# A change to a kernel

A Trainium2 kernel in raw Bass. Each change is traced through the code before it is run; then its result is given, and at the end why.

## The inputs

From the reference program:

~~~python
D_MODEL = 1024
BATCH = 1
SEQ = 512
DEPTH = 4
N_MIXERS = 3
N_A_LAYERS = (DEPTH + 2) // 3
N_B_LAYERS = (DEPTH + 1) // 3
N_C_LAYERS = DEPTH // 3
NORM_EPS = 1e-6
NEG_BIG = -1e30
LB_FLOOR = 1e-30
A_WIDTH = D_MODEL
A_HEAD_DIM = 128
A_HEADS = A_WIDTH // A_HEAD_DIM
A_CHUNK = 64
B_HEAD_DIM = 64
B_HEADS = D_MODEL // B_HEAD_DIM
B_WIDTH = B_HEADS * B_HEAD_DIM
DILATED_GROUPS = ((128, 1), (512, 4), (2048, 16))
B_N_GROUPS = len(DILATED_GROUPS)
ALIBI_MAX_EXP = 8.0
C_WIDTH = D_MODEL
C_CHUNK = 128
C_GROUPS = 8
C_GROUP_DIM = C_WIDTH // C_GROUPS
kernel_name = 'hybrid_hgrn2_dilated_gmlp'
_drawn_inputs = setup_inputs
def setup_inputs(seed: int = 0) -> dict:
    key = jax.random.key(seed)
    ks = jax.random.split(key, 16)
    nrm = jax.random.normal
    f32 = jnp.float32
    return {
        'x': nrm(ks[0], (BATCH, SEQ, D_MODEL), f32),
        'norm_w': 1.0 + 0.02 * nrm(ks[1], (DEPTH, D_MODEL), f32),
        'a_w_in': nrm(ks[2], (N_A_LAYERS, D_MODEL, 4 * A_WIDTH), f32) * D_MODEL ** -0.5,
        'a_lower_bounds': 0.1 * nrm(ks[3], (N_A_LAYERS, A_WIDTH), f32),
        'a_o_norm_w': 1.0 + 0.02 * nrm(ks[4], (N_A_LAYERS, A_HEAD_DIM), f32),
        'a_w_out': nrm(ks[5], (N_A_LAYERS, A_WIDTH, D_MODEL), f32) * A_WIDTH ** -0.5,
        'b_w_in': nrm(ks[6], (N_B_LAYERS, D_MODEL, (3 * B_N_GROUPS + 1) * B_WIDTH), f32) * D_MODEL ** -0.5,
        'b_q_norm_w': 1.0 + 0.02 * nrm(ks[7], (N_B_LAYERS, B_N_GROUPS, B_HEAD_DIM), f32),
        'b_k_norm_w': 1.0 + 0.02 * nrm(ks[8], (N_B_LAYERS, B_N_GROUPS, B_HEAD_DIM), f32),
        'b_w_out': nrm(ks[9], (N_B_LAYERS, B_WIDTH, D_MODEL), f32) * B_WIDTH ** -0.5,
        'c_w_in': nrm(ks[10], (N_C_LAYERS, D_MODEL, 3 * C_WIDTH), f32) * D_MODEL ** -0.5,
        'c_v_norm_w': 1.0 + 0.02 * nrm(ks[11], (N_C_LAYERS, C_WIDTH), f32),
        'c_v_norm_b': 0.02 * nrm(ks[12], (N_C_LAYERS, C_WIDTH), f32),
        'c_w_s': nrm(ks[13], (N_C_LAYERS, C_GROUPS, C_CHUNK, C_CHUNK), f32) * C_CHUNK ** -0.5,
        'c_b_s': 1.0 + 0.1 * nrm(ks[14], (N_C_LAYERS, C_GROUPS, C_CHUNK), f32),
        'c_w_out': nrm(ks[15], (N_C_LAYERS, C_WIDTH, D_MODEL), f32) * C_WIDTH ** -0.5,
    }
def setup_inputs(seed=0):
    import zlib
    import numpy as np
    out = dict(_drawn_inputs(seed))
    spreads = {}
    factors = {'a_lower_bounds': 8.0,
     'a_o_norm_w': 3.845,
     'b_q_norm_w': 8.0,
     'b_k_norm_w': 8.0,
     'c_v_norm_w': 8.0,
     'c_v_norm_b': 8.0}
    for name, (base, spread) in spreads.items():
        noise = np.random.default_rng([zlib.crc32(name.encode()), seed]).standard_normal(out[name].shape)
        drawn = base * np.exp(spread * noise) if base else spread * noise
        out[name] = __import__('jax').numpy.asarray(drawn.astype(out[name].dtype))
    for name, factor in factors.items():
        out[name] = (out[name] * factor).astype(out[name].dtype)
    return out
~~~

## The kernel

This version passes the check below. Parts that the changes do not touch are left out, as marked.

~~~python
from contextlib import ExitStack
import numpy as np
import concourse.bass as bass
from concourse import mybir
F32 = mybir.dt.float32
F32R = mybir.dt.float32r
U8 = mybir.dt.uint8
ALU = mybir.AluOpType
ACT = mybir.ActivationFunctionType
AX = mybir.AxisListType.X
P = 128
D = 1024
S = 512
KT = D // P
TT = S // P
HEADS = D // P
# ... lines 17 to 27 left out
WIDE = 4
NARROW = ((0, 0), (0, 1), (1, 0), (1, 1), (0, 2), (1, 2), (0, 3), (1, 3))
OUT_UNITS = WIDE + len(NARROW)
FINAL = tuple(WIDE + 1 + NARROW.index((1, t)) for t in range(4))
# ... lines 32 to 50 left out
LAYER_IN = (HEADS * A_CHUNKS, HEADS * B_CHUNKS, C_V_CHUNKS + C_UG_CHUNKS, HEADS * A_CHUNKS)
IN0 = [sum(LAYER_IN[:n]) + OUT_CHUNKS * n for n in range(4)]
OUT0 = [IN0[n] + LAYER_IN[n] for n in range(4)]
ACC_OF = (HEADS * A_CHUNKS, HEADS * B_BANKS, 4 * TT + C_UG_CHUNKS, HEADS * A_CHUNKS)
# ... lines 55 to 66 left out
    last = C_V_CHUNKS + C_UG_CHUNKS - 2
# ... lines 68 to 83 left out
    before = np.where(j >= i, j - i - P, MASKED)
# ... lines 85 to 93 left out
def build(nc, x, norm_w, a_w_in, a_lower_bounds, a_o_norm_w, a_w_out, b_w_in, b_q_norm_w, b_k_norm_w,
# ... lines 95 to 101 left out
    with ctx:
# ... lines 103 to 118 left out
        bound = sb("bound", [P, 5, 2, HEADS])
# ... lines 120 to 179 left out
        c_base, at = carve(at, HEADS, P)
        c_ones, at = carve(at, P)
        c_ws, at = carve(at, HEADS, P)
        c_wt, at = carve(at, HEADS, P)
        c_bs, at = carve(at, HEADS, P)
# ... lines 185 to 192 left out
        ps = [ctx.enter_context(nc.psum_tensor(f"ps{n}", [P, S], F32)) for n in (0, 1)]
        scores2 = ctx.enter_context(nc.psum_tensor("scores2", [P, 2 * S], F32))
        ps += [scores2[:, 0:S], scores2[:, S:2 * S]]
        ps += [ctx.enter_context(nc.psum_tensor(f"ps{n}", [P, S], F32)) for n in range(4, 8)]
        acc = ps[0:2]
        score = ps[2:4]
        turn = ps[4:6]
# ... lines 200 to 213 left out
        lo_done = sem("lo_done")
# ... lines 215 to 229 left out
        op_hi_set = sem("op_hi_set")
        op_lo_set = sem("op_lo_set")
        x_new = sem("x_new")
        out_ready = sem("out_ready")
# ... lines 234 to 288 left out
        w_copied = sem("w_copied")
# ... lines 290 to 295 left out
        mg_mul = sem("mg_mul")
# ... lines 297 to 332 left out
        def iterations(eng, body, peeled=0):
            body(0, 0, True, False, False)
            body(0, 1, True, True, False)
            with eng.Fori(1, HEADS // 2 - peeled) as j:
                body(j, 0, True, True, True)
                body(j, 1, True, True, True)
            for j in range(HEADS // 2 - peeled, HEADS // 2):
                body(j, 0, True, True, True)
                body(j, 1, True, True, True)
            body(HEADS // 2, 0, False, True, True)
            body(HEADS // 2, 1, False, False, True)
        def terms(a, b):
            return ((a[0], b[0]), (a[1], b[0]), (a[0], b[1]))
        def h_part(bufs, n, t, half):
            ks = slice(half * 4, half * 4 + 4)
            return bufs[1][:, t, ks] if n == 1 else bufs[0][:, ks, t * P:(t + 1) * P]
# ... lines 349 to 352 left out
            return buf[:].rearrange("p k (r a) -> p k r a", r=DIL[1])[:, :, :, 32 * t:32 * t + 32]
        def gathered(buf, t):
            return buf[:, t].rearrange("p k (r a) -> p k r a", r=DIL[1])
        def h_banks(n, t):
            if t == 1:
                return score
            if t == 2:
                return (obank, spare)
            return turn
        def keys_from(u):
            return P if u == 0 else 0
        def slot_half(bank, k):
            return bank[:, k * 2 * P:(k + 1) * 2 * P]
        def by_token(tokens):
            return tokens.rearrange("p (a r) -> p r a", r=DIL[1])
        def by_residue(bank):
            return bank[:].rearrange("p (r a) -> p r a", r=DIL[1])
        def tile_token(tokens):
            return tokens.rearrange("p (t a r) -> p t r a", t=TT, r=DIL[1])
        def tile_residue(tokens):
            return tokens.rearrange("p (r t a) -> p t r a", t=TT, r=DIL[1])
        def by_tile(bank):
# ... lines 375 to 380 stand in the diff
        def _(sp):
            def load(slot, src, n):
                if static(n):
                    if n >= RAW:
                        sp.wait_ge(lo_done, n - (RAW - 1))
                    sp.dma_start(raw[:, slot], src).then_inc(raw_landed[slot], 16)
                else:
                    split = sp.to_reg(n - (RAW - 1))
                    sp.dma_start(raw[:, slot], src).wait_op(lo_done, split, "sem-ge").then_inc(raw_landed[slot], 16)
            def load_columns(n0, w, cols):
                for c, col in enumerate(cols):
                    load((n0 + c) % RAW, columns(w, col), n0 + c)
            def load_layer(n, w, parts):
                per = len(parts)
                def body(j, par, proj, mix, end):
                    if proj:
                        for c, part in enumerate(parts):
                            if n == 0 and c < 2 and static(j) and j == 0 and par == 0:
                                continue
                            col = j * (2 * P) + (part * D + par * P)
                            if not static(col):
                                col = sp.snap(col)
# ... lines 403 to 409 left out
            for n in range(layers):
# ... lines 411 to 420 left out
                if n == 2:
# ... lines 422 to 424 left out
                    sp.dma_start(c_bs, c_b_s[0:1].to_broadcast([P, HEADS, P])).then_inc(s_cvec, 16)
                    load_columns(IN0[n], c_w_in[0], [D + c * P for c in range(C_V_CHUNKS)])
                    load_columns(IN0[n] + C_V_CHUNKS, c_w_in[0],
                                 [part * D + g * P for g in range(HEADS) for part in (0, 2)])
                load_columns(OUT0[n], w_out, [c * P for c in OUT_COLUMNS])
            for t in range(TT):
                for cols, units in ((slice(0, 768), FINAL[t] - 1), (slice(768, D), FINAL[t])) if t == TT - 1 else ((slice(0, D), FINAL[t]),):
                    sp.wait_ge(x_new, (layers - 1) * OUT_UNITS + units)
                    sp.dma_start(out[0, t * P:(t + 1) * P, cols], xt[:, t, cols]).then_inc(s_out, 16)
            sp.wait_ge(s_out, 16 * (TT + 1))
        @block.gpsimd
        def _(pool):
# ... lines 437 to 447 left out
            def layer_a(idx):
                H0 = HEADS * idx
# ... lines 450 to 474 left out
        def _(pe):
            def feature_step(bank, ring, k, tokens=slice(0, S)):
# ... lines 477 to 481 left out
            def token_step(bank, slots, k, t, tiled=False):
                if isinstance(slots, slice):
                    w = (w_hi[:, slots, k, :], w_lo[:, slots, k, :])
                else:
                    w = tuple(half[:, 0:2 * HALF].rearrange("p (h s) k c -> p h s k c", h=2)[:, :, 0:2, k, :]
                              for half in (w_hi, w_lo))
                if tiled:
                    h = (e_hi[:, t, k], e_lo[:, t, k])
                else:
                    h = (op_hi[:, k, t * P:(t + 1) * P], op_lo[:, k, t * P:(t + 1) * P])
                for p, (a, b) in enumerate(terms(h, w)):
                    last = nc.tensor.matmul(bank, a, b, start=(k == 0 and p == 0), stop=(k == KT - 1 and p == 2))
                return last
# ... lines 495 to 506 left out
                                                   xn[:, t % 2, kk * P:(kk + 1) * P], turned[:])
                    last.then_inc(xT_done, 1)
            def busy(count):
                for _ in range(count):
                    nc.tensor.matmul(acc[1][:, 0:P], zeros, zeros, start=True, stop=True)
            def spread_norm():
                for half in range(2):
                    nc.tensor.matmul((obank, spare)[half][:], ones_row, norm_row[:, half * S:(half + 1) * S],
                                     start=True, stop=True).then_inc(nrow_spread, 1)
            def opening():
                pe.wait_ge(zeros_set, 1)
                busy(4)
                pe.wait_ge(s_nrow, 16)
                spread_norm()
                transpose_x(0, 0)
                busy(2)
                transpose_x(0, 1)
                busy(9)
            def wide(n, k, tiles):
                pe.wait_ge(y_lo, KT * n + k + 1)
                if k == 0:
                    pe.wait_ge(lo_done, OUT0[n] + 4)
                for t in tiles:
# ... lines 530 to 544 stand in the diff
                if n:
                    transpose_x(n, 2)
                for c in range(2):
                    if n % 3 == 0:
                        pe.wait_ge(h_lo, 8 * n + 4)
                        if n:
                            pe.wait_ge(x_new, OUT_UNITS * n - 1 + c)
                        pe.wait_ge(lo_done, IN0[n] + c + 1)
                        for k in range(KT):
                            if n == 0 and c == 1 and k == KT // 2:
                                transpose_x(0, TT - 1)
                            feature_step(acc[c][:, 0:256], a_ring(0, c), k, slice(0, 256))
                    elif n == 2:
                        v_unit(n, 0, c)
                    else:
                        tile_unit(c, 0)
                    if c == 0:
                        transpose_x(n, 3 if n else 2)
                if n == 0:
                    pe.wait_ge(h_lo, 6)
                    pe.wait_ge(s_const, 16 * SMALL_CONSTANTS)
                    nc.tensor.transpose(spare[:, 0:40], vec_rows[:], ident[0:40, 0:40]).then_inc(s_vecT, 1)
                if n % 3 == 0:
                    pe.wait_ge(h_lo, 8 * n + 8)
            def tile_unit(t, part):
                cols = slice(part * 256, part * 256 + 256)
                pe.wait_ge(lo_done, IN0[1] + 2 + 2 * part)
                if part == 0:
                    pe.wait_ge(h_lo, 8 + 2 * t + 2)
                    pe.wait_ge(x_new, OUT_UNITS - 1 + t)
                for k in range(KT):
                    last = token_step(acc[t][:, cols], slice(part * HALF, part * HALF + 2), k, t, tiled=True)
                if part:
                    last.then_inc(acc_ready, 1)
            def v_unit(n, p, t):
                u = 4 * p + t
                bank = v_bank(u)
                if p == 0:
                    pe.wait_ge(lo_done, IN0[n] + 2)
                    pe.wait_ge(h_lo, 8 * n + 2 * t + 2)
                if u < 2:
                    pe.wait_ge(x_new, OUT_UNITS * n - 1 + u)
                elif u >= 4:
                    pe.wait_ge(gelu_done, u - 3)
                for k in range(KT):
                    last = token_step(bank, slice(p % 2 * HALF, p % 2 * HALF + 2), k, t)
                last.then_inc(acc_ready, 1)
            def layer_a(n, idx):
                H0 = HEADS * idx
                def body(j, par, proj, mix, end):
# ... lines 595 to 598 left out
                    def turn_v():
# ... lines 600 to 602 left out
                        for t in range(TT):
                            last = nc.tensor.transpose(turn[0][:, t * P:(t + 1) * P],
                                                       a_v[:, prev, t * P:(t + 1) * P], ident[:])
                        last.then_inc(vT_ready, 1)
                    def scores(g):
# ... lines 608 to 613 left out
                        cols, to = (slice(0, S), bank[:]) if g == 0 else (slice(S, S + 256), bank[:, 0:256])
                        nc.tensor.matmul(to, ones_sq, qk_hi[:, cols], start=True, stop=False)
                        last = nc.tensor.matmul(to, ones_sq, qk_lo[:, cols], start=False, stop=True)
                        last.then_inc(g_ready, 1)
                    def quad_scores(r):
# ... lines 619 to 622 left out
                        for t in range(TT):
                            tile = slice(t * P, (t + 1) * P)
# ... lines 625 to 636 left out
                    def states():
                        pe.wait_ge(kT_done, h + 1)
                        pe.wait_ge(vT_done, h + 1)
                        pe.wait_ge(sd_done, h * KEPT + KEPT)
                        for t in range(TT - 1):
                            last = nc.tensor.matmul(score[0][:, t * P:(t + 1) * P], a_kt[:, t], a_vt[:, t],
                                                    start=True, stop=True)
                        last.then_inc(kv_ready, 1)
# ... lines 645 to 656 left out
                    def turn_o():
# ... lines 658 to 660 left out
                        for t in range(TT):
                            last = nc.tensor.transpose(turn[1][:, t * P:(t + 1) * P], a_on[:, t], ident[:])
# ... lines 663 to 673 left out
                    last_proj = static(i) and i == HEADS - 1
                    def gate_bank(*ks):
                        for k in ks:
                            if k == 0:
                                pe.wait_ge(lo_done, chunk(IN0[n], len(A_PARTS), HEADS // 2 - 1, 1, 3) + 1)
                                pe.wait_ge(q_done, H0 + HEADS)
                            last = feature_step(acc[1][:], a_last_ring(1, 3), k)
# ... lines 681 to 684 left out
                    def first_tile(*ks):
                        for k in ks:
# ... lines 687 to 689 left out
                    def third_tile(*ks):
                        for k in ks:
                            wide(n, k, (2,))
                    def last_tile(*ks):
                        for k in ks:
                            if k == 0:
                                pe.wait_ge(sd_done, h * KEPT + KEPT)
                            wide(n, k, (3,))
                    def second_tile(*ks):
                        for k in ks:
                            if k == 0:
                                pe.wait_ge(gate_done, h + 1)
                            wide(n, k, (1,))
                    def second_half(*ks):
                        for k in ks:
                            wide(n, k, (2, 3))
                    if mix and not proj:
                        scores(0)
                        scores(1)
                        turn_v()
                        gate_bank(3, 4)
                        quad_scores(0)
                        gate_bank(5, 6, 7)
                        quad_scores(1)
                        first_tile(0, 1)
                        second_tile(0, 1)
                        first_tile(2)
                        second_tile(2)
                        first_tile(3)
                        second_tile(3)
                        quad_scores(2)
                        first_tile(4)
                        second_tile(4)
# ... lines 723 to 731 stand in the diff
                        second_tile(6)
                        second_half(3, 4)
                        return
                    steps = {}
                    if mix:
                        for g in range(2):
                            steps[g] = [lambda g=g: scores(g)]
                        steps[1].append(turn_v)
                        for r, at in ((0, 4), (1, 11), (2, 17)):
                            steps[at] = [lambda r=r: quad_scores(r)]
                        steps[21] = [turn_k]
                        steps[23] = [states]
                        steps[27] = [values]
                    if last_proj:
                        for k in range(3):
                            steps[24 + k] = [lambda k=k: gate_bank(k)]
                    if end:
                        steps.setdefault(3, []).append(turn_o)
                    if end and not mix:
                        for k in (KT - 3, KT - 2):
                            steps[3].append(lambda k=k: wide(n, k, (2, 3)))
                    for ks in range(len(A_PARTS) * KT):
                        c, k = divmod(ks, KT)
                        if proj and static(i) and i == 0 and c < 2:
                            last = feature_step(acc[c][:, 256:S], a_ring(par, c), k, slice(256, S))
                            if k == KT - 1:
                                last.then_inc(acc_ready, 1)
                        elif proj and not (last_proj and c == 3):
                            if k == 0:
                                pe.wait_ge(lo_done, chunk(IN0[n], len(A_PARTS), j, par, c) + 1)
                                bank_free(c)
                            last = feature_step(acc[c % 2][:], a_ring(par, c), k)
                            if k == KT - 1:
                                last.then_inc(acc_ready, 1)
                        for step in steps.get(ks, ()):
                            step()
                iterations(pe, body, peeled=1)
            def layer_b(n):
                def body(j, par, proj, mix, end):
# ... lines 771 to 774 left out
                    def turn_qk(b, h=h, later=later):
# ... lines 776 to 782 left out
                        elif later:
                            pe.wait_ge((w_copied, w_diff)[b], h)
                        for t in range(TT):
                            of = b_raw[:, g * 4 + t, part * P:(part + 1) * P] if b < 6 else b_vf[:, t * P:(t + 1) * P]
                            last = nc.tensor.transpose(turn[b % 2][:, t * P:(t + 1) * P], of, ident[:])
                        last.then_inc(qkT_ready, 1)
                    def scores(w):
# ... lines 790 to 794 left out
                        for k in range(2):
                            u = 2 * w + k
                            t = u % TT
                            tile = slice(t * P, (t + 1) * P)
                            for g in (1, 2) if stream else (0,):
                                for e in range(2):
                                    head = slice(e * 64, e * 64 + 64)
                                    if stream:
                                        to, keys = slice((g - 1) * P, g * P), tile
                                    else:
                                        to, keys = slice(keys_from(u), 2 * P), slice(max(t - 1, 0) * P, (t + 1) * P)
# ... lines 806 to 809 left out
                    def turn_p(w):
                        pe.wait_ge(p_done, h * B_SLOTS + (w + 1))
                        for e in range(2):
# ... lines 813 to 816 left out
                            for at in range(keys_from(w), 4 * P, P):
                                k, key = divmod(at, 2 * P)
                                last = nc.tensor.transpose(turn[e][:, at:at + P], b_s[w % 2][:, k, e, key:key + P], ident[:])
                            last.then_inc(pT_ready, 1)
                    def values(w):
# ... lines 822 to 828 left out
                        for at in range(keys_from(w), 4 * P, P):
# ... lines 830 to 832 left out
                            for e in range(2):
                                head = slice(e * 64, e * 64 + 64)
# ... lines 835 to 838 left out
                    def turn_lse():
# ... lines 840 to 842 left out
                        for stream in range(2):
                            for t in range(TT):
                                tile = slice(t * P, (t + 1) * P)
                                last = nc.tensor.transpose(turn[stream][:, tile], b_lse[:, stream, tile], ident[:])
# ... lines 847 to 857 left out
                    def first_half(*ks):
                        for k in ks:
                            if k == 0:
                                pe.wait_ge(vf_done, h + 1)
                                pe.wait_ge(bgate_done, h + 1)
                            wide(n, k, (0, 1))
                    def second_half(*ks):
                        pe.wait_ge(s_biased, h * B_SLOTS + B_SLOTS)
                        for k in ks:
                            wide(n, k, (2, 3))
                    if mix and not proj:
                        scores(0)
                        turn_qk(2)
                        turn_qk(3)
                        first_half(0)
                        turn_qk(4)
                        scores(1)
                        turn_qk(5)
                        first_half(1, 2)
                        turn_qk(6)
                        first_half(3)
                        turn_p(0)
                        scores(2)
                        first_half(4)
                        turn_p(1)
                        values(0)
# ... lines 884 to 894 stand in the diff
                        values(3)
                        second_half(4, 5, 6)
                        return
                    steps = {}
                    if mix:
                        for b in range(B_TURNS):
                            steps.setdefault(QK_TURNS[b], []).append(lambda b=b: turn_qk(b))
                        for s in range(B_SLOTS + 2):
                            at = steps.setdefault(SLOT_AT[s], [])
                            if s < B_SLOTS:
                                at.append(lambda w=s: scores(w))
                            if s >= 2:
                                at.append(lambda w=s - 2: values(w))
                            if 1 <= s <= B_SLOTS:
                                at.append(lambda w=s - 1: turn_p(w))
                        steps[57] = [turn_lse]
                    if static(i) and i == HEADS - 1:
                        steps[74] = [lambda: turn_qk(0, i, True)]
                        steps[77] = [lambda: turn_qk(1, i, True)]
                    begin = 0
                    if static(i) and i == 0:
                        for t in range(2):
                            tile_unit(t, 1)
                        begin = 2 * KT
                    for ks in range(begin, B_BANKS * KT):
                        v, k = divmod(ks, KT)
                        if proj:
                            bank = acc[v % 2]
                            if k == 0:
                                upto = {0: 3, V0_BANK: 4, V0_BANK + 1: 8, GATE_BANK: 9}
                                if v in upto:
                                    pe.wait_ge(lo_done, chunk(IN0[n], len(B_PARTS), j, par, upto[v]) + 1)
# ... lines 927 to 935 left out
                            else:
                                last = token_step(bank[:], None if v < V0_BANK else slice(3, 7), k,
# ... lines 938 to 940 left out
                            elif v == B_BANKS - 1 and static(i) and i == HEADS - 1:
                                last.then_inc(h_free, 1)
                        for step in steps.get(ks, ()):
                            step()
                iterations(pe, body, peeled=1)
            def layer_c(n):
                def turn_weights():
                    pe.wait_ge(cw_masked, 1)
                    pe.wait_ge(h_lo, 8 * n + 8)
                    for g in range(HEADS):
                        last = nc.tensor.transpose(turn[g // 4][:, g % 4 * P:(g % 4 + 1) * P], c_ws[:, g], ident[:])
                    last.then_inc(cwT_ready, 1)
                def weight_sums():
                    pe.wait_ge(cwT_done, 1)
                    pe.wait_ge(c_ones_done, 1)
                    for half in range(2):
                        last = nc.tensor.matmul(turn[half][:], c_ones, c_wt[:, half * 4:half * 4 + 4],
# ... lines 958 to 968 left out
                for p in range(LAYER_IN[n] // 2):
                    if p < 4:
                        pe.wait_ge(lo_done, IN0[n] + 2 * p + 2)
# ... lines 972 to 978 left out
                    for c in range(2):
                        pe.wait_ge(lo_done, IN0[n] + 2 * p + c + 1)
# ... lines 981 to 986 left out
                        for k in range(KT):
                            last = feature_step(acc[c][:], c_ring(2 * p + c), k)
# ... lines 989 to 991 left out
                for g in range(5, HEADS):
# ... lines 993 to 1006 left out
        def _(act):
# ... lines 1008 to 1017 left out
            def split_out(n, chunks):
                for c in chunks:
                    at = OUT0[n] + c
# ... lines 1021 to 1025 left out
            def square(n, t):
                if n == 0:
                    act.wait_ge(s_x[t], 16)
                else:
                    act.wait_ge(x_new, OUT_UNITS * (n - 1) + FINAL[t])
# ... lines 1031 to 1053 left out
            def norm(n):
# ... lines 1055 to 1057 left out
                for t in range(TT):
# ... lines 1059 to 1063 left out
                    if n == 1 and t == 2:
                        act.wait_ge(out_ready, OUT_UNITS - 1)
# ... lines 1066 to 1071 left out
            def set_hi(t):
                if t == 0:
                    act.wait_ge(out_ready, OUT_UNITS)
# ... lines 1075 to 1083 left out
            def split_y(n, k):
                act.wait_ge(y_done, KT * n + k + 1)
                nc.scalar.activation(op_hi[:, k], y[:, k], ACT.Copy).then_inc(y_hi, 1)
            def output_chunks(n):
                act.wait_ge(out_ready, OUT_UNITS * n + WIDE)
# ... lines 1089 to 1091 left out
            def layer_a(n, idx):
                H0, A0, per = HEADS * idx, ACC0[n], len(A_PARTS)
                def body(j, par, proj, mix, end):
# ... lines 1095 to 1097 left out
                    def gate_sigmoid():
# ... lines 1099 to 1101 left out
                        nc.scalar.activation(a_sig[:, 1], acc[1][:], ACT.Sigmoid).then_inc(g_act, 1)
                    def freed_y(*ks):
                        for k in ks:
                            act.wait_ge(h_free, (KT - 1) * (2 * idx) + k + 1)
                            split_y(n, k)
                    if mix and proj:
                        gate_sigmoid()
                    if mix:
# ... lines 1110 to 1112 left out
                        nc.scalar.activation(a_vt, turn[0][:].rearrange("p (t c) -> p t c", t=TT),
# ... lines 1114 to 1120 left out
                    last_proj = static(i) and i == HEADS - 1
# ... lines 1122 to 1128 left out
                    if proj:
                        if static(i) and i == 0:
                            if n:
                                act.wait_ge(out_ready, OUT_UNITS * n)
                        else:
                            act.wait_ge(acc_ready, i * 4 + A0)
                        ring = a_last_ring if static(i) and i == HEADS - 1 else a_ring
# ... lines 1136 to 1141 left out
                        nc.scalar.activation(a_t[:, par, 0:S], acc[0][:], ACT.Sigmoid)
                        nc.scalar.activation(a_sig[:, 2], acc[0][:], ACT.Sigmoid, scale=-1.0).then_inc(f_act, 1)
# ... lines 1144 to 1148 left out
                        nc.scalar.activation(a_sig[:, 0], acc[1][:], ACT.Sigmoid).then_inc(q_act, 1)
# ... lines 1150 to 1170 left out
                    if proj:
# ... lines 1172 to 1174 left out
                        nc.scalar.activation(a_v[:, par], acc[0][:], ACT.Copy).then_inc(v_act, 1)
# ... lines 1176 to 1186 left out
            def layer_b(n):
                B0, per = ACC0[n], len(B_PARTS)
                def body(j, par, proj, mix, end):
# ... lines 1190 to 1193 left out
                    def qk_out(b, h=h, later=later):
# ... lines 1195 to 1199 left out
                        of, to = turn[b % 2][:], b_qk[:, b]
                        if g < 2 and static(h) and h == 0:
                            of, to = by_tile(turn[b % 2]), (tile_token, tile_residue)[g](to)
                        elif g == 0:
                            of, to = by_residue(turn[b % 2]), by_token(to)
                        nc.scalar.activation(to, of, ACT.Copy, scale=vec[:, col:col + 1]).then_inc(qkT_done, 1)
                    def v_out():
# ... lines 1207 to 1209 left out
                        nc.scalar.activation(b_v0, turn[0][:].rearrange("p (t c) -> p t c", t=TT),
# ... lines 1211 to 1221 left out
                    def p_out(w):
# ... lines 1223 to 1226 left out
                        nc.scalar.activation(b_pt[:, 0, first:], turn[0][:, first:], ACT.Copy).then_inc(pT_act, 1)
# ... lines 1228 to 1232 left out
                    def weight_copy():
# ... lines 1234 to 1236 left out
                        nc.scalar.activation(b_w, turn[0][:], ACT.Copy).then_inc(w_copied, 1)
# ... lines 1238 to 1250 left out
                    def unit(u):
                        bank = acc[UNIT_BANK[u] % 2]
# ... lines 1253 to 1264 left out
                    def group0_v():
# ... lines 1266 to 1268 left out
                        nc.scalar.activation(by_token(b_vf), by_residue(acc[0]), ACT.Copy).then_inc(vf_done, 1)
                    def gate():
# ... lines 1271 to 1273 left out
                        nc.scalar.activation(by_token(b_g[:, par]), by_residue(acc[1]), ACT.Copy).then_inc(bgate_done, 1)
                    def roots(units=B_UNITS, of=slice(0, 3 * TT * 4)):
# ... lines 1276 to 1284 left out
                    def freed_y(k):
                        act.wait_ge(h_free, KT + k)
                        split_y(n, k)
# ... lines 1288 to 1314 left out
                    def next_chunk(c):
                        act.wait_ge(acc_ready, i * B_BANKS + (B0 + (V0_BANK if c < 2 else GATE_BANK)))
                        if static(i) and i == HEADS - 1:
# ... lines 1318 to 1321 left out
                    if proj:
# ... lines 1323 to 1339 left out
                        if static(i) and i == HEADS - 1:
                            plan.append((40.1, lambda: roots(TT, slice(0, 32))))
                            plan.append((73.5, lambda: roots(B_UNITS, slice(32, 48))))
# ... lines 1343 to 1355 left out
                    if static(i) and i == HEADS - 1:
# ... lines 1357 to 1363 left out
            def layer_c(n):
                C0 = ACC0[n]
                def weights_out():
                    act.wait_ge(cwT_ready, 1)
                    for half in range(2):
                        last = nc.scalar.activation(c_wt[:, half * 4:half * 4 + 4],
                                                    turn[half][:].rearrange("p (g c) -> p g c", g=4), ACT.Copy)
# ... lines 1371 to 1378 left out
                for p in range(LAYER_IN[n] // 2):
                    def next_pair():
                        before = C0 + (4 * p if p <= 4 else 16 + 2 * (p - 4))
                        if p == 0:
                            act.wait_ge(out_ready, OUT_UNITS * n)
# ... lines 1384 to 1405 left out
                    gelu(16 + g, acc[0][:], S)
# ... lines 1407 to 1409 left out
                    nc.scalar.activation(c_g[:, 0], acc[1][:], ACT.Sigmoid).then_inc(cg_act, 1)
                for k in range(KT - 1):
                    split_y(n, k)
# ... lines 1413 to 1418 left out
            for n in range(layers):
# ... lines 1420 to 1427 left out
                split_y(n, KT - 1)
                output_chunks(n)
        @block.vector
        def _(dve):
            def split_lo(slot, ring, n):
                dve.wait_ge(hi_done, n + 1)
                nc.vector.tensor_tensor(w_lo[:, ring], raw[:, slot], w_hi[:, ring].bitcast(F32),
                                        ALU.subtract).then_inc(lo_done, 1)
            def split_lo_chunk(n0, per, j, par, c, rings):
                split_lo(landed(n0, per, j, par, c)[0], rings(par, c), chunk(n0, per, j, par, c))
            def split_lo_out(n, c):
                split_lo((OUT0[n] + c) % RAW, OUT_RING[c], OUT0[n] + c)
            def split_lo_first(n, c):
                split_lo((IN0[n] + c) % RAW, first_ring(c), IN0[n] + c)
            def scale(n, t):
# ... lines 1443 to 1449 left out
                for half in range(2):
                    cols = slice(half * 512, (half + 1) * 512)
                    if n == 0 and t == 0:
                        dve.wait_ge(nrow_spread, half + 1)
                    weight = (obank, spare)[half][:] if n == 0 and t < 2 else norm_b[:, cols]
                    nc.vector.scalar_tensor_tensor(xn[:, t % 2, cols], xt[:, t, cols], stat[:, 8 + t:9 + t],
# ... lines 1456 to 1462 left out
                scale(0, 2)
                split_lo_first(0, 1)
                scale(0, 3)
                h_lo_parts(0, 2)
                h_lo_parts(0, 3)
            def h_lo_part(n, t, half, at):
                dve.wait_ge(h_hi, 8 * n + at + 1)
                nc.vector.tensor_tensor(h_part(lo_bufs, n, t, half), turned_part(n, t, half),
                                        h_part(hi_bufs, n, t, half).bitcast(F32), ALU.subtract).then_inc(h_lo, 1)
            def set_lo(t):
                dve.wait_ge(out_ready, OUT_UNITS)
                dve.wait_ge(h_lo, 8 + 2 * t + 2)
                nc.vector.tensor_copy(spread(op_lo, t), gathered(e_lo, t)).then_inc(op_lo_set, 1)
            def h_lo_parts(n, t):
                for half in range(2):
                    h_lo_part(n, t, half, 2 * t + half)
            def split_y(n, k):
                dve.wait_ge(y_hi, KT * n + k + 1)
                nc.vector.tensor_tensor(op_lo[:, k], y[:, k], op_hi[:, k].bitcast(F32),
                                        ALU.subtract).then_inc(y_lo, 1)
            def residual(n):
                def add(u):
                    if u < WIDE:
# ... lines 1486 to 1492 stand in the diff
                    add(u)
                    if u == WIDE:
                        split_lo_out(n, OUT_CHUNKS - 1)
                    if n + 1 < layers and u in (WIDE + 1, WIDE + 2):
                        split_lo_first(n + 1, u - WIDE - 1)
                    if n == 0 and u == WIDE + 6:
                        split_lo_first(1, 2)
                    if n + 1 < layers and u in (7, 8, 9, 11):
                        t = (7, 8, 9, 11).index(u)
                        scale(n + 1, t)
                        if n == 0 and t == 3:
                            split_lo_first(1, 3)
                        if t:
                            h_lo_parts(n + 1, t - 1)
                if n + 1 < layers:
                    if n == 0:
                        set_lo(0)
                    h_lo_parts(n + 1, TT - 1)
                    if n == 0:
                        set_lo(1)
            def bounds():
                steps = [0]
                def step(ins):
# ... lines 1516 to 1538 left out
            def layer_a(n, idx):
                H0 = HEADS * idx
# ... lines 1541 to 1544 left out
                def body(j, par, proj, mix, end):
# ... lines 1546 to 1549 left out
                    def gate():
                        dve.wait_ge(g_act, h + 1)
                        nc.vector.tensor_tensor(a_gate[:, prev], acc[1][:], a_sig[:, 1], ALU.mult).then_inc(gate_done, 1)
# ... lines 1553 to 1566 left out
                    def query():
                        dve.wait_ge(q_act, i + (H0 + 1))
                        nc.vector.tensor_tensor(a_q[:, par], acc[1][:], a_sig[:, 0], ALU.mult).then_inc(q_done, 1)
# ... lines 1570 to 1653 left out
                    def o_norm(of):
                        dve.wait_ge(oroot_done, of + 1)
                        nc.vector.reciprocal(a_ss[:, 2], a_ss[:, 1]).then_inc(rs_done, 1)
                        dve.wait_ge(rs_done, of + 1)
                        if not static(of) or of > H0:
                            dve.wait_ge(oT_ready, of)
                        nc.vector.tensor_tensor(a_on, obank[:].rearrange("p (t c) -> p t c", t=TT),
                                                a_ss[:, 2].unsqueeze(2).to_broadcast([P, TT, P]),
                                                ALU.mult).then_inc(on_done, 1)
                    def into_y():
                        dve.wait_ge(oT_ready, h)
                        nc.vector.scalar_tensor_tensor(y[:, i - 2], turn[1][:], vec[:, 16 + idx:17 + idx],
                                                       a_gate[:, par], ALU.mult, ALU.mult).then_inc(y_done, 1)
                    last_proj = static(i) and i == HEADS - 1
                    ring = a_last_ring if last_proj else a_ring
                    if mix and not proj:
                        move_queries(0)
                        far_queries(0)
                        farthest_queries(0)
                        dve.wait_ge(o_ready, h)
                        taken(0)
                        keep_own()
                        taken(1)
# ... lines 1677 to 1682 stand in the diff
                            dve.wait_ge(s_mask, 16)
                        if later:
                            dve.wait_ge(o_ready, h)
                        taken(0)
                        far_queries(0)
                        keep_own()
                        taken(1)
                        kept(1)
                        farthest_queries(0)
                        keep_pairs()
                        gate()
                    if proj:
                        split_lo_chunk(IN0[n], len(A_PARTS), j, par, 2, ring)
                    if end and not (mix and not proj):
                        into_y()
                    for r in range(len(QUADS)):
                        if mix:
                            taken(2 + r)
                            kept(2 + 3 * r)
                            move_queries(2 * r + 1)
                            keep_quad(r, 1)
                            moved(2 * r + 2)
                            kept(3 + 3 * r)
                            move_queries(2 * r + 2)
                            keep_quad(r, 2)
                            kept(4 + 3 * r)
                            if r + 1 < len(QUADS):
                                far_queries(r + 1)
                            elif proj:
                                query()
                            else:
                                o_norm(h - 1)
                            keep_quad(r, 3)
                            if r + 1 < len(QUADS):
                                farthest_queries(r + 1)
                        if proj:
                            if r == 0:
                                split_lo_chunk(IN0[n], len(A_PARTS), j, par, 3, ring)
                                if last_proj:
                                    split_lo_out(n, 0)
                            if r == 1:
                                forget()
                                decays((0, 1, 2))
                            if r == 2:
                                if not mix:
                                    query()
                                decays((3, 4))
# ... lines 1730 to 1736 stand in the diff
                                split_y(n, 3)
                            if r == 1:
                                o_squares(h - 1)
                                split_y(n, 4)
                                split_y(n, 5)
                            if r == 2:
                                into_y()
                    if proj:
                        products()
                        decays((5, 6))
                    if proj:
                        pair_products()
                    if mix:
                        carry()
                    if proj:
                        split_products()
                    if mix and not proj:
                        split_y(n, 6)
                        for c in (4, 5, 6):
                            split_lo_out(n, c)
                    if last_proj:
                        split_lo_out(n, 1)
                    elif proj:
# ... lines 1760 to 1765 left out
            def layer_b(n):
                B0 = ACC0[n]
                dve.wait_ge(s_dist, 16)
                def body(j, par, proj, mix, end):
# ... lines 1770 to 1773 left out
                    def unit(u):
                        bank = acc[UNIT_BANK[u] % 2]
# ... lines 1776 to 1794 left out
                    def invert(at=0, of=slice(0, 3 * TT * 4)):
# ... lines 1796 to 1803 left out
                    def bias(w):
# ... lines 1805 to 1808 left out
                        for e in range(2):
                            dve.wait_ge(s_ready, h * 8 + (2 * w + e + 1))
                            for g in (1, 2) if stream else (0,):
                                to = slice((g - 1) * P, g * P) if stream else slice(0, 2 * P)
# ... lines 1813 to 1835 left out
                    def normalise(w):
                        of, p = slice(4 * w, 4 * w + 4), b_s[w % 2]
# ... lines 1838 to 1850 left out
                    def p_out(w):
# ... lines 1852 to 1855 left out
                        nc.vector.tensor_copy(b_pt[:, 1, first:], turn[1][:, first:]).then_inc(pT_dve, 1)
# ... lines 1857 to 1865 left out
                    def weight_difference():
                        dve.wait_ge(lseT_ready, h * 2 + 2)
                        dve.wait_ge(w_copied, h + 1)
                        nc.vector.tensor_tensor(by_token(b_w), by_residue(turn[1]), by_token(b_w),
# ... lines 1870 to 1886 left out
                    if mix and not proj:
                        bias(0)
                        peak(0)
                        split_y(n, 3)
# ... lines 1891 to 1893 left out
                        split_y(n, 4)
# ... lines 1895 to 1898 left out
                        split_y(n, 5)
# ... lines 1900 to 1904 left out
                        split_y(n, 6)
# ... lines 1906 to 1916 left out
                    if proj:
# ... lines 1918 to 1925 left out
                        if static(i) and i == HEADS - 1:
                            plan.append((41, lambda: invert(0, slice(0, 32))))
                            plan.append((41.1, lambda: norm_qk((0, 1))))
                            plan.append((74.0, lambda: invert(1, slice(32, 48))))
# ... lines 1930 to 1949 left out
                    if static(i) and i == HEADS - 1:
                        for k in range(3):
                            plan.append((79 + k / 10, lambda k=k: split_y(n, k)))
# ... lines 1953 to 1955 left out
            def layer_c(n):
                nc.vector.memset(c_ones, 1.0).then_inc(c_ones_done, 1)
                dve.wait_ge(s_cvec, 48)
                nc.vector.tensor_tensor(c_ws, c_ws, causal.unsqueeze(1).to_broadcast([P, HEADS, P]),
                                        ALU.mult).then_inc(cw_masked, 1)
                def bases():
                    dve.wait_ge(c_sums_ready, 1)
                    for g in range(HEADS):
                        last = nc.vector.scalar_tensor_tensor(c_base[:, g], turn[g // 4][:, g % 4 * P:(g % 4 + 1) * P],
# ... lines 1965 to 2019 left out
                for g in range(HEADS):
# ... lines 2021 to 2024 left out
                    for of in range(2):
                        if g + 1 < HEADS:
# ... lines 2027 to 2033 left out
                    gelu(16 + g, acc[0][:], S, y[:, g], meanwhile)
                    if g == HEADS - 1:
# ... lines 2036 to 2038 left out
                    nc.vector.tensor_tensor(c_g[:, 1], c_g[:, 0], acc[1][:], ALU.mult).then_inc(cgate_done, 1)
# ... lines 2040 to 2042 left out
                    if g == HEADS - 1:
                        for k in (0, 1):
                            split_y(n, k)
                    if g >= 3:
                        gated(g - 3)
                for g, k in ((5, 2), (6, 3), (7, 4)):
                    split_y(n, k)
                    gated(g)
                for k in (5, 6):
                    split_y(n, k)
# ... lines 2053 to 2059 left out
            for n in range(layers):
# ... lines 2061 to 2066 left out
                split_y(n, KT - 1)
# ... lines 2068 to 2084 left out
~~~

## The check

Each version is built for the chip and then run in the instruction-level simulator with its race detector on. The run must end, and the outputs must be finite and agree with the reference within bounds. A version can fail by a data race, a semaphore race, a deadlock, NaN or inf, wrong values, a read of memory that it has not written, or a refusal by the build. The simulator fills memory that was never written with NaN and refuses most reads of bytes that still belong to an earlier tile.

## Change 1, to the kernel above

~~~diff
--- before.py
+++ after.py
@@ -375,6 +375,8 @@
             return bank[:].rearrange("p (t r a) -> p t r a", t=TT, r=DIL[1])
         def wide_bank(n, t):
             return acc[t] if t < 2 else ((obank, spare) if n == 2 else score)[t - 2]
+        def narrow_bank(n, u):
+            return turn[0] if u == WIDE and n == 1 else acc[u % 2]
         def v_bank(u):
             return (acc[0], acc[1], score[0], score[1])[u % 4][:, 0:256]
         @block.sync
@@ -530,15 +532,26 @@
                     last = token_step(wide_bank(n, t)[:], None, k, t)
                     if k == KT - 1:
                         last.then_inc(out_ready, 1)
+            def narrow(n, u, ks):
+                b, t = NARROW[u - WIDE]
+                for k in ks:
+                    last = token_step(narrow_bank(n, u)[:, 0:256], (slice(2, 6, 3), slice(4, 7, 2))[b], k, t)
+                    if k == KT - 1:
+                        last.then_inc(out_ready, 1)
             def output_projection(n):
+                ahead = KT - 1 if n == 1 else 0
+                if ahead:
+                    pe.wait_ge(lo_done, OUT0[n] + 6)
+                    if n == 1:
+                        pe.wait_ge(w_copied, HEADS)
+                    narrow(n, WIDE, range(ahead))
                 wide(n, KT - 1, range(TT))
                 for u, (b, t) in enumerate(NARROW, WIDE):
                     if t == 0:
                         pe.wait_ge(lo_done, OUT0[n] + 6 + 2 * b)
-                    pe.wait_ge(x_new, OUT_UNITS * n + (u - WIDE + 1 if u < WIDE + 2 else u - 1))
-                    for k in range(KT):
-                        last = token_step(acc[u % 2][:, 0:256], (slice(2, 6, 3), slice(4, 7, 2))[b], k, t)
-                    last.then_inc(out_ready, 1)
+                    if u > WIDE or not ahead:
+                        pe.wait_ge(x_new, OUT_UNITS * n + (u - WIDE + 1 if u < WIDE + 2 else u - 1))
+                    narrow(n, u, range(ahead if u == WIDE else 0, KT))
                     if n + 1 < layers and u in (8, 9):
                         transpose_x(n + 1, u - 8)
             def lead_in(n):
@@ -723,9 +736,10 @@
                         first_tile(5)
                         turn_k()
                         second_tile(5)
+                        states()
+                        last_tile(0)
                         turn_o()
-                        states()
-                        last_tile(0, 1, 2)
+                        last_tile(1, 2)
                         values()
                         third_tile(0, 1, 2)
                         first_tile(6)
@@ -884,11 +898,11 @@
                         scores(3)
                         first_half(5)
                         values(1)
+                        second_half(0)
                         turn_p(2)
-                        second_half(0)
+                        second_half(1)
                         values(2)
                         first_half(6)
-                        second_half(1)
                         turn_p(3)
                         second_half(2, 3)
                         turn_lse()
@@ -1486,7 +1500,7 @@
                         t, cols, of = u, slice(0, 512), wide_bank(n, u)[:]
                     else:
                         b, t = NARROW[u - WIDE]
-                        cols, of = slice(512 + b * 256, 768 + b * 256), acc[u % 2][:, 0:256]
+                        cols, of = slice(512 + b * 256, 768 + b * 256), narrow_bank(n, u)[:, 0:256]
                     dve.wait_ge(out_ready, OUT_UNITS * n + u + 1)
                     nc.vector.tensor_tensor(xt[:, t, cols], xt[:, t, cols], of, ALU.add).then_inc(x_new, 1)
                 for u in range(OUT_UNITS):
@@ -1677,6 +1691,7 @@
                         kept(1)
                         keep_pairs()
                         split_lo_out(n, 2)
+                        split_y(n, 0)
                     elif mix:
                         move_queries(0)
                         if static(h) and h == 0:
@@ -1730,7 +1745,6 @@
                         if mix and not proj:
                             if r == 0:
                                 split_lo_out(n, 3)
-                                split_y(n, 0)
                                 split_y(n, 1)
                                 gate()
                                 split_y(n, 2)
~~~

### Trace

1. The hunks, in diff order.
   - `narrow_bank(n, u)` is new. It gives `turn[0]` for n=1, u=4, and `acc[u % 2]` otherwise.
   - PE `narrow` and `output_projection`: for n=1, k=0..6 of unit 4 run before `wide(n, KT - 1, ...)`, behind new waits on `lo_done` and `w_copied`. The `x_new` wait of that unit is dropped.
   - PE layer A, last body: `states()` and `last_tile(0)` go ahead of `turn_o()`. Banks are `score[0]`, `score[1]` and `turn[1]`.
   - PE layer B, last body: `second_half(0)` goes before `turn_p(2)`, and `second_half(1)` before `values(2)`. Banks are `score[0:2]`.
   - DVE residual: the operand becomes `narrow_bank(n, u)[:, 0:256]`.
   - DVE layer A, last body: `split_y(n, 0)` moves from the tail of r=0 to just after `split_lo_out(n, 2)`.

2. Shapes and accumulation of the new unit. KT=8, so `ahead` is 7. `narrow(1, 4, range(7))` issues k=0..6, and `start=(k == 0 and p == 0)` opens the group in `turn[0][:, 0:256]`. Later `narrow(1, 4, range(7, 8))` issues k=7 with `stop` and increments `out_ready`. Between them `wide(1, 7, range(4))` writes `acc[0]`, `acc[1]`, `score[0]` and `score[1]`. The Trainium skill says a first matmul clears the written-bits only of its own 2 KiB bank in the quadrants it writes, so no start there touches the bank of `turn[0]`. Within the group there is one start. For n=0, 2, 3 the range is 0..7 in `acc[0]`, with the old wait.

3. Are the operands of k=0..6 ready? The layer B tail ends with `second_half(4, 5, 6)`, and `wide` there waits `y_lo >= 8 + 7` for k=6. So `op_hi` and `op_lo` slices 0..6 are final. The weights are ring slots 2 and 5, behind `lo_done >= OUT0[1] + 6`, the same count the old code used for b=0. Data is covered.

4. Can that earlier `lo_done` wait hang? It now precedes the wide k=7 matmuls, so chunks 0..5 must be split without needing `out_ready` of wide. The residual splits only `OUT_CHUNKS - 1` at u=4, and b=1 needs `OUT0 + 8`, so the one chunk tied to that point is chunk 7. ACT's `output_chunks` waits `OUT_UNITS * n + WIDE`, and its body is left out. The exact places of chunks 4 and 5 in layer B are left out too. In layer A the printed DVE code splits 4, 5, 6 before the final `split_y`. Nothing printed makes chunks 4 or 5 wait for wide.

5. Is `turn[0]` free when unit 4 starts? The last writer in layer B is `turn_lse()`, whose stream 0 goes to `turn[0]`. Its reader is `nc.scalar.activation(b_w, turn[0][:], ACT.Copy).then_inc(w_copied, 1)`, one per head. `w_copied >= HEADS` = 8 is reached only after head 7. DVE's `weight_difference` reads `turn[1]`, another bank. The passing code frees these banks with the same pair, `(w_copied, w_diff)[b]`. Earlier readers of `turn[0]` come before `turn_lse` in PE order, whose own waits are left out but unchanged. The bank is free, and the transposes that ACT's copy reads are already issued, so this wait does not block itself on them.

6. Is `turn[0]` read before it is written again? DVE `add(4)` waits `out_ready >= 12 + 5`, which PE reaches after wide's four increments and the k=7 narrow. The read names `narrow_bank(1, 4)`, the same bank. Next writer: `transpose_x(2, 0)` after u=8, where `h_banks(2, 0)` is `turn`. Before u=8 PE waits `x_new >= 12 + 7`, meaning `add(6)` is done, so `add(4)` at 17 is done. This is ordered.

7. Do the `acc` banks still have their waits for n=1? u=5 uses `acc[1]` and waits `x_new >= 14`, which is `add(1)`, the reader of wide tile 1. u=6 uses `acc[0]` and waits `x_new >= 17`, later than the needed `add(0)`. u=7 waits 18, so `add(5)` has freed `acc[1]`. The last, u=11, waits 22, covering `add(9)`. Nothing in this ring is uncovered; the removed wait guarded `acc[0]`, which unit 4 no longer uses here.

8. Layer A: does `states()` before `turn_o()` wait on something behind `turn_o`? It waits `kT_done`, `vT_done` and `sd_done >= h * KEPT + KEPT`. DVE's final kept step is `keep_quad(2, 3)`. Ahead of it is `o_norm(h - 1)`, which waits `oT_ready` at `of` = h-1, an earlier transpose. The DVE wait for the moved `turn_o` is `into_y()` with `oT_ready >= h`, and it follows `keep_quad(2, 3)` at r=2. So `sd_done` does not depend on `turn_o`. `turn_k()` already precedes `states()`. The ACT order around the copy for `kT_done` is left out; a `split_y` of slice 6 there ahead of it would matter, but no printed line shows that.

9. Layer A banks. `states` writes `score[0]`, while `last_tile` writes `score[1]` via `wide_bank(n, 3)`, with `sd_done` waited at k=0. The k order 0, then 1, 2 is kept. `turn_o` writes `turn[1]` later than before relative to `states`, which only adds ordering. `values()` still follows `states()`.

10. DVE `split_y(n, 0)` earlier. It waits `y_hi >= KT * n + 1` and writes `op_lo[:, 0]`. The old readers are the projection's k=0 steps; ACT's `freed_y` waits `h_free` for k before `split_y`, and `y_hi` carries that order to DVE. Can DVE block r=0 work that ACT needs first? `gate_bank(0)` ran in the preceding PE body at step 24, so `h_free` for slice 0 does not need the last body's r=0. The place of ACT's call is left out, and the printed ACT head of the body shows only the copy of v. PE's `first_tile(0, 1)` gains the value sooner.

11. Layer B: `second_half(0)` waits `s_biased >= h * B_SLOTS + B_SLOTS`, now ahead of `turn_p(2)`. Could `bias(3)` sit behind `p_out(2)` on DVE? `scores(3)` is issued before, and `bias(3)` waits `s_ready` from it. It writes `b_s[1]`, whose last PE reader is `turn_p(1)`, already issued. The data therefore needs nothing from `turn_p(2)`; the hidden DVE order could still make a cycle. The score banks are free once all four biases are done, so the matmuls do not race. Order of k: 0, 1, then 2, 3.

12. Forecast. The riskiest visible access is the early use of `turn[0]`, closed by `pe.wait_ge(w_copied, HEADS)` before it and by the `x_new` wait of u=8 after it. The remaining risk is a hang through queue orders not printed (steps 4, 8, 10, 11); no printed line forms a cycle. The expected outcome is a pass.

Verdict before the run: it passes the check (chance of passing: 80 in 100).

### Result

The version passed the check.

## Why change 1 passed

A near version failed with a data race:

~~~text
PsumBankConflict: PSUM bank conflict (core 0): PE WRITE(ps4) and the earlier Activation READ(ps4) both use PSUM bank 4, partitions 0-31, and nothing orders them: the earlier instruction is Activation instruction #636 and engine PE is only synchronized with Activation instructions through #635.
Prior Instruction I-9665 : ACT Activation wait:S[mg_mul]>=7 out=[dt.float32@scratch_set+4096:[[17072, 128], [1, 512]]] in=[dt.float32@ps4_set:[[512, 128], [1, 512]], 0, 1, 0] func=ActivationFunctionType.Copy  update:S[w_copied]++1
[cut]
~~~

From that version to this one:

~~~diff
--- before.py
+++ after.py
@@ -543,4 +543,6 @@
                 if ahead:
                     pe.wait_ge(lo_done, OUT0[n] + 6)
+                    if n == 1:
+                        pe.wait_ge(w_copied, HEADS)
                     narrow(n, WIDE, range(ahead))
                 wide(n, KT - 1, range(TT))
~~~

The change could most easily have broken at the new early use of `turn[0]`. For n=1, `narrow(n, WIDE, range(ahead))` starts matmuls into `turn[0][:, 0:256]` right after layer B, where ACT reads that bank last: `nc.scalar.activation(b_w, turn[0][:], ACT.Copy).then_inc(w_copied, 1)`. The line `pe.wait_ge(w_copied, HEADS)` keeps PE behind the eighth copy.

The near version differs only by lacking that wait. Its message names PE WRITE(ps4) against an Activation READ(ps4) by a Copy that increments `w_copied`; `turn = ps[4:6]`, so ps4 is `turn[0]`. That Copy waits `S[mg_mul]>=7`, and PE was synchronized with Activation only through #635, one instruction short of the reader, #636. The other waits on the path, `lo_done` and `y_lo`, evidently did not cover it.

The deciding rule is the Trainium skill's: two engines on one PSUM bank and quadrant at once collide, so they must be ordered by semaphore. The checker enforces this by demanding an order. On the chip a collision would need the accesses to overlap in time; not run.

At the other end, DVE reads the bank under `out_ready`, and PE's `x_new` wait before u=8 precedes `transpose_x(2, 0)`.

The trace in hindsight. The forecast was right, and step 5 decided it: the `w_copied` wait frees `turn[0]`, exactly the pair in the near version's message. Recounted: `ahead` is 7; u=8 waits 12+7=19, which covers `add(4)` at 17; u=5, 6, 7 and 11 wait 14, 17, 18 and 22. Steps 4, 8, 10 and 11 rested on left-out queue orders (the places of chunks 4 and 5, ACT's order around `kT_done`, ACT's `freed_y` call, the DVE order around `p_out(2)`). The pass settles in the simulator that none of these makes a hang.

To carry over. When matmuls are moved ahead into a PSUM bank that another engine evacuates, find that bank's last reader and check that a wait of the matmul engine covers that reader's completion, here the wait for all eight `w_copied` increments.
